# A change to a kernel

A Trainium2 kernel in Tile. Each change is traced through the code before it is run; then its result is given, and at the end why.

## The inputs

From the reference program:

~~~python
D_MODEL = 1024
BATCH = 1
SEQ = 1024
DEPTH = 1
D_CONV_BR = D_MODEL
CONV_A_WIDTH = 3
SSM_EXPAND = 2
D_SSM = SSM_EXPAND * D_MODEL
SSM_HEAD_DIM = 64
SSM_HEADS = D_SSM // SSM_HEAD_DIM
SSM_GROUPS = 4
HEADS_PER_GROUP = SSM_HEADS // SSM_GROUPS
SSM_STATE = 128
SSM_CONV_WIDTH = 4
SSM_CHUNK = 128
D_XBC = D_SSM + 2 * SSM_GROUPS * SSM_STATE
SPLIT_SIZES = (
    D_CONV_BR,
    D_CONV_BR,
    D_CONV_BR,
    D_CONV_BR,
    D_SSM,
    D_XBC,
    SSM_HEADS,
    D_MODEL,
    D_MODEL,
)
N_IN = sum(SPLIT_SIZES)
DEEPNORM_ALPHA = (2 * DEPTH) ** 0.25
DEEPNORM_BETA = (8 * DEPTH) ** -0.25
LN_EPS = 1e-5
RMS_EPS = 1e-5
DT_MIN = 1e-3
DT_MAX = 1e-1
A_INIT_MIN = 1.0
A_INIT_MAX = 16.0
kernel_name = "hybrid_shortconv_ssd_gated_merge_deepnorm"
_drawn_inputs = setup_inputs
def setup_inputs(seed: int = 0) -> dict:
    key = jax.random.key(seed)
    ks = jax.random.split(key, 20)
    f32 = jnp.float32
    nrm = lambda k, shape, s: jax.random.normal(k, shape, f32) * s
    x = jax.random.normal(ks[0], (BATCH, SEQ, D_MODEL), f32)
    ln_in_g = 1.0 + nrm(ks[1], (D_MODEL,), 0.02)
    ln_in_b = nrm(ks[2], (D_MODEL,), 0.02)
    w_in = nrm(ks[3], (DEPTH, D_MODEL, N_IN), D_MODEL ** -0.5)
    conv_a_w = nrm(ks[4], (DEPTH, CONV_A_WIDTH, D_CONV_BR), CONV_A_WIDTH ** -0.5)
    w_a_out = nrm(ks[5], (DEPTH, D_CONV_BR, D_MODEL), DEEPNORM_BETA * D_CONV_BR ** -0.5)
    conv_s_w = nrm(ks[6], (DEPTH, SSM_CONV_WIDTH, D_XBC), SSM_CONV_WIDTH ** -0.5)
    conv_s_b = nrm(ks[7], (DEPTH, D_XBC), 0.01)
    u = jax.random.uniform(ks[8], (DEPTH, SSM_HEADS), f32)
    dt0 = jnp.exp(u * (math.log(DT_MAX) - math.log(DT_MIN)) + math.log(DT_MIN))
    dt_bias = dt0 + jnp.log(-jnp.expm1(-dt0))
    a_log = jnp.log(jax.random.uniform(ks[9], (DEPTH, SSM_HEADS), f32, A_INIT_MIN, A_INIT_MAX))
    d_skip = 1.0 + nrm(ks[10], (DEPTH, SSM_HEADS), 0.1)
    norm_s_g = 1.0 + nrm(ks[11], (DEPTH, D_SSM), 0.02)
    w_s_out = nrm(ks[12], (DEPTH, D_SSM, D_MODEL), DEEPNORM_BETA * D_SSM ** -0.5)
    w_o = nrm(ks[13], (DEPTH, D_MODEL, D_MODEL), DEEPNORM_BETA * D_MODEL ** -0.5)
    ln_g = 1.0 + nrm(ks[14], (DEPTH, D_MODEL), 0.02)
    ln_b = nrm(ks[15], (DEPTH, D_MODEL), 0.02)
    return {"x": x, "ln_in_g": ln_in_g, "ln_in_b": ln_in_b, "w_in": w_in,
            "conv_a_w": conv_a_w, "w_a_out": w_a_out, "conv_s_w": conv_s_w, "conv_s_b": conv_s_b,
            "dt_bias": dt_bias, "a_log": a_log, "d_skip": d_skip, "norm_s_g": norm_s_g,
            "w_s_out": w_s_out, "w_o": w_o, "ln_g": ln_g, "ln_b": ln_b}
def setup_inputs(seed=0):
    import zlib
    import numpy as np
    out = dict(_drawn_inputs(seed))
    spreads = {}
    factors = {'conv_s_b': 8.0, 'd_skip': 4.519, 'norm_s_g': 8.0, 'ln_g': 2.878, 'ln_b': 2.865}
    for name, (base, spread) in spreads.items():
        noise = np.random.default_rng([zlib.crc32(name.encode()), seed]).standard_normal(out[name].shape)
        drawn = base * np.exp(spread * noise) if base else spread * noise
        out[name] = __import__('jax').numpy.asarray(drawn.astype(out[name].dtype))
    for name, factor in factors.items():
        out[name] = (out[name] * factor).astype(out[name].dtype)
    return out
~~~

## The kernel

This version passes the check below. Parts that the changes do not touch are left out, as marked.

~~~python
from contextlib import ExitStack
import concourse.bass as bass
import concourse.tile as tile
from concourse import mybir
from concourse._compat import with_exitstack
F32 = mybir.dt.float32
F32R = mybir.dt.float32r
AF = mybir.ActivationFunctionType
ALU = mybir.AluOpType
PSUM = bass.MemoryType.PSUM
P = 128
L = 1024
D = 1024
KT = D // P
HALF = 512
NCH = 8
H = 32
G = 4
HD = 64
HG = 4
ALPHA = 2.0 ** 0.25
EPS = 1e-5
T_U, T_B, T_C, T_ZA, T_ZS, T_X, T_BM, T_CM, T_GA, T_GS = 0, 8, 16, 24, 32, 48, 64, 68, 72, 80
C_CW, C_CB, C_CA, C_LG, C_LB, C_NG, C_D = 0, 96, 120, 144, 152, 160, 176
@with_exitstack
def trunk_kernel(ctx: ExitStack, tc: tile.TileContext, x, w_in, w_dt, w_a, w_s, w_o, par, con,
                 dt_bias, a_log, ln_in_g, ln_in_b, ln_g, ln_b, out):
    nc = tc.nc
    V, S, Gp, PE, SP = nc.vector, nc.scalar, nc.gpsimd, nc.tensor, nc.sync
    def dram(name, n):
        return [tc.dram_tile([P, L], F32, name=f"{name}{j}") for j in range(n)]
# ... lines 32 to 37 left out
    cst = ctx.enter_context(tc.tile_pool(name="cst", bufs=1))
    con_t = cst.tile([P, 512], F32, name="con_t")
    ident, upper, slow, ones = (con_t[:, i * P:(i + 1) * P] for i in range(4))
    par_t = cst.tile([P, 192], F32, name="par_t")
    def pc(col):
        return par_t[:, col:col + 1]
    eps_t = cst.tile([P, 1], F32, name="eps_t")
    V.memset(eps_t, EPS)
    mv_t = cst.tile([P, NCH, 2], F32, name="mv_t")
    rs_t = cst.tile([P, NCH], F32, name="rs_t")
    nb_t = cst.tile([P, NCH], F32, name="nb_t")
    dt_t = cst.tile([P, H, NCH], F32, name="dt_t")
    cum_t = cst.tile([P, H, NCH], F32, name="cum_t")
    dte_t = cst.tile([P, H, NCH], F32, name="dte_t")
    cdec_t = cst.tile([P, H, NCH], F32, name="cdec_t")
    def rsqrt(pool, r, v, n, tag):
        ve = pool.tile([P, n], F32, tag=tag + "a", name=tag + "a")
        q = pool.tile([P, n], F32, tag=tag + "b", name=tag + "b")
        S.activation(q, v, AF.Sqrt, bias=eps_t, scale=1.0)
        V.tensor_scalar(ve, v, EPS, -0.5, ALU.add, ALU.mult)
        V.reciprocal(r, q)
        if n == 1:
            V.scalar_tensor_tensor(q, r, ve, r, ALU.mult, ALU.mult)
        else:
            V.tensor_tensor(q, r, r, ALU.mult)
            V.tensor_tensor(q, q, ve, ALU.mult)
        V.scalar_tensor_tensor(r, q, 1.5, r, ALU.add, ALU.mult)
    def finish_stats(pool, st, mv, rs, nb, tag):
        V.bn_aggr(mv, st)
        rsqrt(pool, rs, mv[:, 1:2], 1, tag)
        V.scalar_tensor_tensor(nb, mv[:, 0:1], -1.0, rs, ALU.mult, ALU.mult)
    def sub_split(lo, full, hi, eng):
        return eng.tensor_tensor(lo, full, hi.bitcast(F32), ALU.subtract)
    def flat(t):
        return t.rearrange("p k f -> p (k f)")
    seen, behind = [None], {}
    def pin(keep):
        traced, new = nc.cur_bb.bb.instructions, []
        for ins in reversed(traced):
            if ins is seen[0]:
                break
            new.append(ins)
        seen[0] = traced[-1]
        for ins in reversed(new if keep else []):
            if ins.engine in behind:
                tc.add_manual_dep(ins, behind[ins.engine].name,
                                  mybir.DependencyInfo(mybir.DependencyClass.NoSync, mybir.DependencyReason.DATA),
                                  reason="pin")
            behind[ins.engine] = ins
    hp = tc.alloc_tile_pool(name="hp", bufs=1, side="right", reuse_waits="tile")
    ap = ctx.enter_context(tc.tile_pool(name="A", bufs=1, reuse_waits="tile"))
    pa = ctx.enter_context(tc.tile_pool(name="PA", bufs=1, space=PSUM, reuse_waits="tile"))
    est = tc.alloc_tile_pool(name="E", bufs=1, reuse_waits="tile")
    def unit(i, name):
        return hp.tile([P, 2, HALF], F32R, tag=f"q{i}", name=name)
    def full_unit(i, name):
        return hp.tile([P, L], F32, tag=f"q{i}", name=name)
    n_o = [0]
    def otile(name, i=None):
        if i is None:
            i = n_o[0] % 4
            n_o[0] += 1
        return ap.tile([P, L], F32, tag=f"O{i}", name=name)
    def cv(name):
        return ap.tile([P, L], F32, tag="cv", name=name, bufs=2)
    def rawt(name):
        return ap.tile([P, HALF], F32, tag="raw", name=name, bufs=8)
    def bank(tag, name):
        return pa.tile([P, HALF], F32, tag=tag, name=name, bufs={"U": 2, "yy": 2}.get(tag, 1))
    B = {}
    PLACE = {"t2": 0, "t1": 1, "t3": 2, "t4": 3}
    def b_unit(n, k):
        i = 4 * k + PLACE[n] if n in PLACE else 16 + 4 * ("b11", "b21", "b22").index(n) + k
        B[n, k] = unit(i, f"{n}_{k}")
        return B[n, k]
    POST = [16 + k for k in range(4)] + [20 + k for k in range(4)]
    POST += [4 * k + PLACE[n] for n in ("t2", "t1", "t3", "t4") for k in range(4)] + [24 + k for k in range(4)]
    PROD = {1: ("a11", "b11"), 2: ("a12", "b21"), 3: ("s4", "b22"), 4: ("a22", "t4"),
            5: ("s1", "t1"), 6: ("s2", "t2"), 7: ("s3", "t3")}
    def xp(i):
        return ("cv", T_X + 2 * i, T_X + 2 * i + 1)
    def zp(i):
        return ("zs", T_ZS + 2 * i, T_ZS + 2 * i + 1)
    conv_pairs = [(("uc", T_U + i, T_C + i), ("bz", T_B + i, T_ZA + i)) for i in range(KT)]
    gates = [("ga", T_GA + 2 * i, T_GA + 2 * i + 1) for i in range(4)]
    gates += [("gs", T_GS + 2 * i, T_GS + 2 * i + 1) for i in range(4)]
    EARLY = 3
    pairs = [zp(0), zp(1), gates[0], ("cv", T_BM, T_CM), xp(0), xp(1)]
    group_at = {0: len(pairs) - 1}
    for g in range(1, G):
        pairs += [("cv", T_BM + g, T_CM + g), *conv_pairs[2 * g - 2], xp(2 * g), zp(2 * g),
                  *(conv_pairs[2 * g - 1] if g < G - 1 else ()), xp(2 * g + 1), zp(2 * g + 1)]
        group_at[g] = len(pairs) - 1
    pairs += [gates[1], *conv_pairs[5], gates[2], *conv_pairs[6], gates[3], *conv_pairs[7], *gates[4:]]
    NP = len(pairs)
    assert NP == 44
    items = [("p", p, j) for j in (1, 2, 3, 6, 5, 7, 4) for p in range(EARLY)]
    late = None
    for p in range(EARLY, NP):
        items += [("p", p, 1)] + ([late] if late else []) + [("p", p, j) for j in (2, 6, 5, 7, 4)]
# ... lines 138 to 140 left out
    WAVE = 3
# ... lines 142 to 145 left out
    LA, LF = 3, 5
    START = 7 * EARLY
    raws, s1s, ops = {}, {}, {}
    def fetch_block(i, w):
        blocks = raws.setdefault(("p", i), {})
        k0 = (int(w[2]) - 1) * HALF
        blocks[w] = est.tile([P, HALF], F32, name=f"e{i}_{w}") if i < 2 else rawt(f"raw{i}_{w}")
        SP.dma_start(blocks[w], w_in[pairs[i][int(w[1])], :, k0:k0 + HALF])
    def fetch(n):
        if n >= len(items) or items[n][:2] in raws or items[n] in raws:
            return
        kind, i, j = items[n]
        if kind == "p":
            for w in ("a11", "a12", "a21", "a22"):
                fetch_block(i, w)
        else:
            r = rawt(f"raw_{kind}{i}_{j}")
            SP.dma_start(r, w_a[i, :, j * HALF:(j + 1) * HALF] if kind == "a" else
                         w_s[4 * i + j // 2, :, j % 2 * HALF:(j % 2 + 1) * HALF])
            raws[items[n]] = r
    def combine(p):
# ... lines 167 to 169 left out
        s1, s2 = (est.tile([P, HALF], F32, name=f"e{n}_{p}") if p < 2 and n == "s1" else
                  r["a11"] if p < 2 else ap.tile([P, HALF], F32, tag=n, name=f"{n}_{p}") for n in ("s1", "s2"))
        eng = V if p == 1 else Gp
        fs = [lambda: eng.tensor_tensor(s1, r["a21"], r["a22"], ALU.add),
              lambda: eng.tensor_tensor(s2, s1, r["a11"], ALU.subtract),
              lambda: eng.tensor_tensor(r["a21"], r["a11"], r["a21"], ALU.subtract)]
        if p < 2:
            fs = [fs[0], fs[2], fs[1]]
        for i, f in enumerate(fs):
            ins = q(eng, f) if p < EARLY else f()
            if p == 2 and i == 0:
                tc.add_manual_dep(ins.ins, b22_done[0].name,
                                  mybir.DependencyInfo(mybir.DependencyClass.Sync, mybir.DependencyReason.DATA), reason="later")
        s1s[p] = {"s1": s1, "s3": r["a21"], "s2": s2}
    def combine_last(p):
        if "s4" in s1s[p]:
            return
        a12 = raws["p", p]["a12"]
        eng = V if p < 2 else Gp
        f = lambda: eng.tensor_tensor(a12, a12, s1s[p]["s2"], ALU.subtract)
        q(eng, f) if p < EARLY else f()
        s1s[p]["s4"] = a12
    def source(n):
        kind, i, j = items[n]
        if kind != "p":
            return raws[items[n]]
        which = PROD[j][0]
        if which[0] == "s":
            combine(i)
            if which == "s4":
                combine_last(i)
            return s1s[i][which]
        return raws["p", i][which]
    his = {}
    def prep_hi(n, eng=None):
        if n >= len(items) or n in his:
            return
        fetch(n)
        src = source(n)
        kind, i, j = items[n]
        hi = his[n] = ap.tile([P, 4, P], F32R, tag="whi", name=f"whi{kind}{i}_{j}", bufs=LA + 1)
        if eng is None and 2 * EARLY <= n < START:
            q(S, lambda: S.activation(flat(hi), src, AF.Copy))
        elif eng is None:
            S.activation(flat(hi), src, AF.Copy)
        else:
            eng.tensor_copy(flat(hi), src)
    def prep_lo(n):
        if n >= len(items) or n in ops:
            return None
        kind, i, j = items[n]
        lo = ap.tile([P, 4, P], F32R, tag="wlo", name=f"wlo{kind}{i}_{j}", bufs=LA)
        ops[n] = his[n], lo
        return sub_split(flat(lo), source(n), flat(his[n]), V)
    def prep(n, eng=None):
        prep_hi(n, eng)
        return prep_lo(n)
# ... lines 227 to 230 left out
    def load_rows(s):
        xt = full_unit(s, f"x{s}")
        SP.dma_start(xt, x[s * P:(s + 1) * P, :])
        xs.append(xt)
# ... lines 235 to 255 left out
    wdt = est.tile([P, KT, 2 * H], F32R, name="wdt")
# ... lines 257 to 259 left out
    last = {}
    def q(eng, f):
        if eng in last:
            with tc.issue_after(last[eng].ins):
                ins = f()
        else:
            ins = f()
        last[eng] = ins
        return ins
    lst = {}
    def stats(s, i):
        if i == 0:
            lst[s] = cst.tile([P, 2, 6], F32, tag="lst", name=f"lst{s}", bufs=2)
        q(V, lambda: V.bn_stats(lst[s][:, i, :], xs[s][:, i * HALF:(i + 1) * HALF]))
        if i == 1:
            q(V, lambda: V.bn_aggr(mv_t[:, s, :], lst[s]))
    def factors(s, between=lambda: None):
        ss = slice(s, s + 2)
        ve, r0 = (cst.tile([P, 2], F32, tag=f"ln{i}", name=f"ln{i}_{s}") for i in range(2))
        r = rs_t[:, ss]
        q(S, lambda: S.activation(r0, mv_t[:, ss, 1], AF.Sqrt, bias=eps_t, scale=1.0))
        q(V, lambda: V.tensor_scalar(ve, mv_t[:, ss, 1], EPS, -0.5, ALU.add, ALU.mult))
        between()
        q(V, lambda: V.reciprocal(r, r0))
        q(V, lambda: V.tensor_tensor(r0, r, r, ALU.mult))
        q(V, lambda: V.tensor_tensor(r0, r0, ve, ALU.mult))
        q(V, lambda: V.scalar_tensor_tensor(r, r0, 1.5, r, ALU.add, ALU.mult))
        q(V, lambda: V.scalar_tensor_tensor(nb_t[:, ss], mv_t[:, ss, 0], -1.0, r, ALU.mult, ALU.mult))
    def norm(s, eng):
        xt, r, nb = xs[s], rs_t[:, s:s + 1], nb_t[:, s:s + 1]
        if eng is V:
            q(V, lambda: V.tensor_scalar(xt, xt, r, nb, ALU.mult, ALU.add))
        else:
            q(S, lambda: S.activation(xt, xt, AF.Identity, bias=nb, scale=r))
    hf = [{}, {}]
    def evac(hf_i, k, ps):
        if k % 4 not in hf[hf_i]:
            hf[hf_i][k % 4] = full_unit(8 + 2 * (k % 4) + hf_i, f"hf{hf_i}{k % 4}")
        full = hf[hf_i][k % 4][:, k // 4 * HALF:(k // 4 + 1) * HALF]
        q(S, lambda: S.activation(full, ps, AF.Identity, bias=pc(C_LB + k), scale=pc(C_LG + k)))
        name = {(0, 0): "b11", (0, 1): "b21", (1, 1): "b22"}.get((hf_i, k // 4))
        if name:
            u = b_unit(name, k % 4)
            q(V, lambda: V.tensor_copy(u[:, 0, :], full))
            q(V, lambda: sub_split(u[:, 1, :], full, u[:, 0, :], V))
    for s in (0, 1):
        stats(s, 0)
        stats(s, 1)
    trs = [bank(t, f"tr0{i}") for i, t in enumerate(("U", "cx", "yy", "yy", "U", "c4", "tr", "st"))]
    factors(0, lambda: stats(2, 0))
    norm(0, S)
# ... lines 311 to 316 left out
    norm(2, S)
    Gp.tensor_copy(wdt[:, :, 0:H], wdt_raw)
    Gp.tensor_tensor(wdt[:, :, H:], wdt_raw, wdt[:, :, 0:H].bitcast(F32), ALU.subtract)
    with tc.issue_after(last[V].ins):
        last[V] = prep(0, V)
    combine(0)
    for s in (0, 1, 3, 2):
        for k in range(KT):
            q(PE, lambda: PE.transpose(trs[k][:, s % 4 * P:(s % 4 + 1) * P], xs[s][:, k * P:(k + 1) * P], ident))
        for i in range(4 if s == 1 else 0):
            q(PE, lambda: PE.matmul(trs[7][:, 256:HALF], lhsT=warm[:, :P], rhs=warm[:, :256], start=True, stop=True))
    for k in range(KT):
        evac(0, k, trs[k])
# ... lines 330 to 343 left out
    def second_half(ks, tags):
        trs = {k: bank(t, f"tr1{k}") for k, t in zip(ks, tags)}
        for k in ks:
            for s in (4, 5, 7, 6):
                q(PE, lambda: PE.transpose(trs[k][:, s % 4 * P:(s % 4 + 1) * P], xs[s][:, k * P:(k + 1) * P], ident))
        for k in ks:
            evac(1, k, trs[k])
    def lower_quarter():
        combine_last(0)
        prep_hi(2 * EARLY)
        combine(1)
        q(V, lambda: prep_lo(2 * EARLY))
        second_half((4, 5, 6, 7), ("c4", "tr", "st", "cx"))
        b22_done.append(last[V].ins)
        combine_last(1)
        prep_hi(2 * EARLY + 1)
        q(V, lambda: prep_lo(2 * EARLY + 1))
    def upper_quarter():
        second_half((0, 1, 2, 3), ("cx", "st", "cx", "st"))
        prep_hi(2 * EARLY + 2)
    def quarter_sums():
        for k in range(4):
            b11, b21 = hf[0][k][:, :HALF], hf[0][k][:, HALF:]
            b12, b22 = hf[1][k][:, :HALF], hf[1][k][:, HALF:]
            tt = cv(f"t12_{k}"), cv(f"t34_{k}")
            t = {"t1": tt[0][:, :HALF], "t2": tt[0][:, HALF:], "t3": tt[1][:, :HALF], "t4": tt[1][:, HALF:]}
            V.tensor_tensor(t["t1"], b12, b11, ALU.subtract)
            V.tensor_tensor(t["t2"], b22, t["t1"], ALU.subtract)
            V.tensor_tensor(t["t3"], b22, b12, ALU.subtract)
            V.tensor_tensor(t["t4"], b21, t["t2"], ALU.subtract)
            for n in ("t2", "t1", "t3", "t4"):
                u = b_unit(n, k)
                S.activation(u[:, 0, :], t[n], AF.Copy)
                sub_split(u[:, 1, :], t[n], u[:, 0, :], V)
    def dt_project(hf_i):
        dps = bank("c4", f"dps{hf_i}")
        steps = [(k, "b11") for k in range(4)] + ([(k, "t1") for k in range(4)] if hf_i else [])
        steps += [(k, "b22" if hf_i else "b21") for k in range(4, KT)]
        for i, (k, n) in enumerate(steps):
            u = B[n, k % 4]
            PE.matmul(dps[:2 * H, :], lhsT=wdt[:, k, :], rhs=u[:, 0, :], start=(i == 0), stop=False)
            PE.matmul(dps[:2 * H, :], lhsT=wdt[:, k, :], rhs=u[:, 1, :], start=False, stop=(i == len(steps) - 1))
        S.activation(dT[hf_i][:2 * H, :], dps[:2 * H, :], AF.Copy)
    w4 = []
    def dt_turn():
        trd = bank("tr", "trd")
        trd3 = trd.rearrange("p (c h) -> p c h", c=NCH)
        for c in range(NCH):
            PE.transpose(trd3[:, c, :], dT[c // 4][:2 * H, c % 4 * P:(c % 4 + 1) * P], ident[:2 * H, :2 * H])
        w4.append(cv("w4").rearrange("p (i h c) -> p i h c", i=4, h=H))
        v = w4[0][:, 0]
        S.activation(v, trd3[:, :, 0:H].rearrange("p c h -> p h c"), AF.Copy)
        V.tensor_tensor(v, v, trd3[:, :, H:].rearrange("p c h -> p h c"), ALU.add)
        V.tensor_tensor(v, v, db_t.unsqueeze(2).to_broadcast([P, H, NCH]), ALU.add)
    def dt_steps():
# ... lines 399 to 401 left out
        S.activation(e, v, AF.Abs)
        S.activation(e, e, AF.Exp, bias=0.0, scale=-1.0)
        S.activation(al_t, al_t, AF.Exp)
        yield
        V.tensor_scalar(s1, e, 2.0, None, ALU.add)
        V.reciprocal(s2, s1)
        V.tensor_tensor(s1, e, s2, ALU.mult)
# ... lines 409 to 411 left out
        for i, d in enumerate((13, 11, 9, 7, 5, 3, 1)):
            V.tensor_tensor(e, e, s2, ALU.mult)
            V.tensor_scalar(e, e, 2.0 / d, None, ALU.add)
            if i % 2:
                yield
        V.tensor_tensor(e, e, s1, ALU.mult)
        V.tensor_scalar(v, v, 0.0, None, ALU.max)
        V.tensor_tensor(dt_t, v, e, ALU.add)
        V.scalar_tensor_tensor(s1, dt_t, -1.0, al_t.unsqueeze(2).to_broadcast([P, H, NCH]), ALU.mult, ALU.mult)
        yield
        yield
        pc1, pc2 = bank("tr", "pc1"), bank("st", "pc2")
        PE.matmul(pc1[:, 0:256], lhsT=upper, rhs=s1f, start=True, stop=True)
        PE.matmul(pc1[:, 256:512], lhsT=slow, rhs=s1f, start=True, stop=True)
# ... lines 426 to 430 left out
        for i in range(2):
            PE.transpose(pc2[:, 256 + i * P:256 + (i + 1) * P], cumf[:, i * P:(i + 1) * P], ident)
        ce = cv("ceT")
        cT, eT = (ce[:, i * 256:(i + 1) * 256].rearrange("p (i l) -> p i l", i=2) for i in range(2))
        V.tensor_copy(cT.rearrange("p i l -> p (i l)"), pc2[:, 256:512])
        S.activation(eT.rearrange("p i l -> p (i l)"), pc2[:, 256:512], AF.Exp)
        yield
        for i in range(2):
            rows = slice(i * 16, (i + 1) * 16)
            SP.dma_start(cum_d[rows, :].rearrange("h (c l) -> (h c) l", c=NCH), cT[:, i, :])
            SP.dma_start(ecum_d[rows, :].rearrange("h (c l) -> (h c) l", c=NCH), eT[:, i, :])
        yield
    kept, taken = {}, set()
    def take(p, o1, o2):
        kind, ta, tb = pairs[p]
        if kind == "uc":
            i = ta - T_U
            def scale():
                kept[i] = cv(f"acc{i}")
                S.activation(kept[i], o1, AF.Copy, scale=pc(C_CA + 3 * i + 2))
            def conv():
                acc = kept[i]
                for d in (1, 2):
                    V.scalar_tensor_tensor(acc[:, d:], o1[:, :L - d], pc(C_CA + 3 * i + 2 - d), acc[:, d:], ALU.mult, ALU.add)
# ... lines 455 to 457 left out
            def first():
                V.tensor_tensor(o1, o1, kept.pop(i), ALU.mult)
                S.activation(o2, o2, AF.Silu)
            steps = [first, lambda: V.tensor_tensor(o2, o2, o1, ALU.mult), lambda: SP.dma_start(ya_d[i], o2)]
        elif kind == "cv":
            o = {}
            def bias(t, r):
                j = t - T_X
                o[t] = cv(f"cv{t}")
                S.activation(o[t], r, AF.Identity, bias=pc(C_CB + j), scale=pc(C_CW + 4 * j + 3))
            def tap(t, r, d):
                c = C_CW + 4 * (t - T_X) + 3 - d
                V.scalar_tensor_tensor(o[t][:, d:], r[:, :L - d], pc(c), o[t][:, d:], ALU.mult, ALU.add)
            def close(t):
                j = t - T_X
                S.activation(o[t], o[t], AF.Silu)
                S.dma_start(xg_d[j // 4][:, j % 4, :] if j < 16 else bc_d[(j - 16) % 4][:, (j - 16) // 4, :], o[t])
            steps = [lambda: bias(ta, o1), lambda: (tap(ta, o1, 1), bias(tb, o2)), lambda: tap(ta, o1, 2),
                     lambda: tap(ta, o1, 3), lambda: (tap(tb, o2, 1), close(ta)), lambda: tap(tb, o2, 2),
                     lambda: tap(tb, o2, 3), lambda: close(tb)]
        else:
            def gate(t, r):
                S.activation(r, r, AF.Silu if kind == "zs" else AF.Sigmoid)
                S.dma_start({"zs": lambda: zs_d[(t - T_ZS) // 4][:, (t - T_ZS) % 4, :], "ga": lambda: sga_d[t - T_GA],
                             "gs": lambda: sgs_d[t - T_GS]}[kind](), r)
# ... lines 483 to 487 left out
        else:
            for d, f in enumerate(steps):
                later.setdefault(now[0] + d, []).append(f)
    later, now = {}, [0]
    sd = {}
    XT, ZS, BC, EM, YT, XD, XW, CB, BS, ST = ({} for _ in range(10))
    def srows(g, c):
        return slice(c * P, (c + 1) * P)
    def s_load(n):
        g, c = divmod(n, NCH)
        cs = srows(g, c)
        for i in range(2):
            EM[n, i] = sd["p"].tile([P, HG, P], F32, tag="em", name=f"em{n}_{i}", bufs=4)
            h0 = 8 * g + 4 * i
            SP.dma_start(EM[n, i], cum_d[h0:h0 + HG, cs].partition_broadcast(P))
        BC[n] = sd["p"].tile([P, 2, P], F32, tag="bc", name=f"bc{n}", bufs=2)
        SP.dma_start(BC[n], bc_d[g][:, :, cs])
    def s_load_x(n):
        g, c = divmod(n, NCH)
        XT[n] = sd["p"].tile([P, 4, P], F32, tag="x", name=f"xT{n}", bufs=2)
        SP.dma_start(XT[n], xg_d[g][:, :, srows(g, c)])
    def s_load_y(n):
        g, c = divmod(n, NCH)
        YT[n] = sd["p"].tile([P, 4, P], F32, tag="y", name=f"y{n}", bufs=2)
        if c > 0:
            for i in range(2):
                src = ecum_d[8 * g:8 * g + 8, srows(g, c)].rearrange("(t i) l -> i t l", i=2)[i]
                SP.dma_start(YT[n][i * HD:(i + 1) * HD], src.partition_broadcast(HD))
    def s_load_z(n):
        g, c = divmod(n, NCH)
        ZS[n] = sd["p"].tile([P, 4, P], F32, tag="z", name=f"z{n}", bufs=1)
        SP.dma_start(ZS[n], zs_d[g][:, :, srows(g, c)])
    def s_decay(n, i):
        g, c = divmod(n, NCH)
        em = EM[n, i]
        for h in range(HG):
            S.activation(em[:, h, :], em[:, h, :], AF.Relu, bias=cum_t[:, 8 * g + 4 * i + h, c:c + 1], scale=-1.0)
        for j in range(2 if i else 0):
            S.activation(EM[n, j], EM[n, j], AF.Exp, bias=0.0, scale=-1.0)
    def s_turn(n, i):
        g, c = divmod(n, NCH)
        ps = bank("tr", f"tr{n}_{i}")
        for t in range(2):
            PE.transpose(ps[:, t * P:(t + 1) * P], XT[n][:, 2 * i + t, :], ident)
        hs = slice(8 * g + 4 * i, 8 * g + 4 * i + HG)
        if i == 0:
            if c < NCH - 1:
                PE.transpose(ps[:, 256:384], BC[n][:, 0, :], ident)
            PE.matmul(ps[:, 384:512], lhsT=BC[n][:, 0, :], rhs=BC[n][:, 1, :], start=True, stop=True)
            CB[n] = sd["p"].tile([P, P], F32, tag="cb", name=f"cb{n}", bufs=1)
            V.tensor_tensor(CB[n], ps[:, 384:512], upper, ALU.mult)
            if c < NCH - 1:
                BS[n] = sd["p"].tile([P, P], F32, tag="bs", name=f"bs{n}", bufs=2)
                S.activation(BS[n], ps[:, 256:384], AF.Copy)
        xd = sd["p"].tile([P, HG, HD], F32, tag="xd", name=f"xd{n}_{i}", bufs=2)
        V.tensor_tensor(xd, ps[:, 0:256].rearrange("p (h d) -> p h d", h=HG),
                        dt_t[:, hs, c].unsqueeze(2).to_broadcast([P, HG, HD]), ALU.mult)
        XD[n, i] = xd
    def s_mask(n):
        for i in range(2):
            V.tensor_tensor(EM[n, i], EM[n, i], CB[n].unsqueeze(1).to_broadcast([P, HG, P]), ALU.mult)
    def s_weigh(n):
        g, c = divmod(n, NCH)
        for i in range(2 if c < NCH - 1 else 0):
            hs = slice(8 * g + 4 * i, 8 * g + 4 * i + HG)
            xw = XW[n, i] = sd["p"].tile([P, HG, HD], F32, tag="xw", name=f"xw{n}_{i}", bufs=2)
            Gp.tensor_tensor(xw, XD[n, i], dte_t[:, hs, c].unsqueeze(2).to_broadcast([P, HG, HD]), ALU.mult)
    YA, YB, NS_ = {}, {}, {}
    def s_main(n):
        g, c = divmod(n, NCH)
        YA[n] = bank("yy", f"ya{n}")
        if c > 0:
            YB[n] = bank("yy", f"yb{n}")
            for t in range(4):
                PE.matmul(YB[n][:, t * P:(t + 1) * P], lhsT=ST[g][:, t * P:(t + 1) * P], rhs=BC[n][:, 1, :],
# ... lines 563 to 568 left out
        if c < NCH - 1:
            st = bank("st", f"st{n}")
            for i in range(2):
                PE.matmul(st[:, i * 256:(i + 1) * 256], lhsT=BS[n], rhs=XW[n, i].rearrange("p h d -> p (h d)"),
                          start=True, stop=True)
            if c == 0:
                ST[g] = sd["p"].tile([P, HALF], F32, tag="S", name=f"S{g}", bufs=1)
                S.activation(ST[g], st, AF.Copy)
            else:
                s3 = ST[g].rearrange("p (h d) -> p h d", h=8)
                Gp.tensor_tensor(s3, s3, cdec_t[:, 8 * g:8 * g + 8, c].unsqueeze(2).to_broadcast([P, 8, HD]), ALU.mult)
                NS_[n] = st
    def s_state(n):
        if n in NS_:
            g = n // NCH
            V.tensor_tensor(ST[g], NS_[n], ST[g], ALU.add)
    def s_rows(n):
        g, c = divmod(n, NCH)
        y = YT[n].rearrange("p t l -> p (t l)")
        if c > 0:
            V.tensor_tensor(y, YB[n], y, ALU.mult)
            V.tensor_tensor(y, YA[n], y, ALU.add)
        else:
            S.activation(y, YA[n], AF.Copy)
    def s_gate(n):
        g, c = divmod(n, NCH)
        y = YT[n]
        for t in range(4):
            V.scalar_tensor_tensor(y[:, t, :], XT[n][:, t, :], pc(C_D + 4 * g + t), y[:, t, :], ALU.mult, ALU.add)
    def s_gate_z(n):
        V.tensor_tensor(YT[n], YT[n], ZS[n], ALU.mult)
    def s_square(n):
        S.activation(ZS[n], YT[n], AF.Square)
    def s_fold(n):
        z = ZS[n]
        Gp.tensor_tensor(z[:, 0:2, :], z[:, 0:2, :], z[:, 2:4, :], ALU.add)
        Gp.tensor_tensor(z[:, 0, :], z[:, 0, :], z[:, 1, :], ALU.add)
    def s_store(n):
        g, c = divmod(n, NCH)
        SP.dma_start(gat_d[g][:, :, srows(g, c)], YT[n])
    MS, RR = {}, {}
    def s_sum(n):
        g, c = divmod(n, NCH)
        if c == 0:
            MS[g] = cst.tile([P, NCH], F32, tag="ms", name=f"ms{g}")
        ps = bank("tr", f"trs{n}")
        PE.matmul(ps[:, 256:257], lhsT=ZS[n][:, 0, :], rhs=ones[:, 0:1], start=True, stop=True)
        S.activation(MS[g][:, c:c + 1], ps[:, 256:257], AF.Copy, scale=1.0 / 512.0)
        if c == NCH - 1:
            RR[g] = cst.tile([P, NCH], F32, tag="rr", name=f"rr{g}")
            rsqrt(cst, RR[g], MS[g], NCH, "rq")
    def s_root(n):
        g, c = divmod(n, NCH)
        if c == NCH - 1:
            ps = bank("tr", f"trr{g}")
            PE.transpose(ps[:NCH, 256:384], RR[g], ident)
            row = sd["p"].tile([NCH, P], F32, tag="row", name=f"row{g}", bufs=1)
            S.activation(row, ps[:NCH, 256:384], AF.Copy)
            SP.dma_start(rst_d[g].squeeze(0).rearrange("(c p) -> c p", p=P), row)
    NS = G * NCH
    micro = []
    def stage(*fs):
        fs = [f for f in fs if f[1] < NS]
        if fs:
            micro.append((max(f[1] for f in fs) // NCH, fs))
    stage((s_load, 0), (s_load_x, 0))
    stage((s_load, 1), (s_load_x, 1), (s_load_y, 0))
# ... lines 636 to 640 left out
    for n in range(NS):
# ... lines 642 to 647 left out
        stage((s_sum, n), (s_store, n))
    stage((lambda n: None, NS - 1))
    stage((s_root, NS - 1))
    def start_post():
        sd["p"].release()
        xp_ = sd["x"] = tc.alloc_tile_pool(name="X", bufs=1, reuse_waits="tile")
        for k in range(KT):
            r = xtile(k % 7, f"ya{k}")
            SP.dma_start(r, ya_d[k])
            ya_raw[k] = r
    def turn_ya(k):
        halves("a", k, ya_raw[k], (2 * k, 2 * k + 1), eng=Gp)
    def xtile(i, name, dt=F32, shape=(P, L)):
        return sd["x"].tile(list(shape), dt, tag=f"x{i}", name=name)
    ya_raw, Y, sga, M, WO, sy = {}, {}, {}, {}, {}, {}
    def post_unit(i, name):
        return unit(POST[i], name) if i < 28 else xtile(i - 28, name, F32R, (P, 2, HALF))
    def halves(s, k, src, places, rest_later=False, eng=None):
        parts = [src[:, hf_i * HALF:(hf_i + 1) * HALF] for hf_i in range(2)]
        us = [post_unit(i, f"{s}_{k}{hf_i}") for hf_i, i in enumerate(places)]
        for hf_i in range(2):
            Y[s, k, hf_i] = us[hf_i]
            S.activation(us[hf_i][:, 0, :], parts[hf_i], AF.Copy)
        def rests():
            for u, part, e in zip(us, parts, (V, eng or V)):
                sub_split(u[:, 1, :], part, u[:, 0, :], e)
        if rest_later:
            later.setdefault(now[0] + 1, []).append(rests)
        else:
            rests()
    YP = list(range(16, 32)) + list(range(16))
    GT = [("x", 4), ("x", 5), ("x", 6), ("o", 2), ("o", 3)]
    rb_t = {}
    def place(where, name):
        kind, i = where
        return xtile(i, name) if kind == "x" else otile(name, i) if kind == "o" else cv(name)
    def prep_y(t):
        g, k = divmod(t, 4)
        if k == 0:
            rb_t[g] = cv(f"rb{g}")
            SP.dma_start(rb_t[g], rst_d[g].squeeze(0).partition_broadcast(P))
        rb = rb_t[g]
        y = place(GT[t % 5], f"gt{t}")
        SP.dma_start(y, gat_d[g][:, k, :])
        def work():
            V.scalar_tensor_tensor(y, y, pc(C_NG + t), rb, ALU.mult, ALU.mult)
            halves("y", t, y, YP[2 * t:2 * t + 2], True)
        later.setdefault(now[0] + 1, []).append(work)
    n_bank = [0]
    def pbank(name):
        n_bank[0] += 1
        return bank(("U", "cx", "yy", "tr", "U", "c4", "yy", "st")[n_bank[0] % 8], name)
    def mm3(ps, hi, lo, k, u, start, stop):
        PE.matmul(ps, lhsT=hi[:, k, :], rhs=u[:, 0, :], start=start, stop=False)
        PE.matmul(ps, lhsT=hi[:, k, :], rhs=u[:, 1, :], start=False, stop=False)
        PE.matmul(ps, lhsT=lo[:, k, :], rhs=u[:, 0, :], start=False, stop=stop)
    hcols = (slice(0, HALF), slice(HALF, L))
    abank = {}
    a0, s0 = item_at["a", 0, 0], item_at["s", 0, 0]
# ... lines 707 to 709 left out
    SG = [("x", 5), ("x", 6), ("x", 4), ("c", 0), ("c", 0), ("o", 2), ("o", 3), ("o", 1)]
    gy_at = {s0 + 5: 0, s0 + 7: 1, s0 + 9: 2}
    for j in range(WAVE, KT):
        gy_at[item_at["s", 1 if j == KT - 1 else 0, j]] = j
    def item_a(j, kh, hi, lo):
        if kh == 0:
            sga[j] = otile(f"sga{j}", j % 2)
            SP.dma_start(sga[j], sga_d[j])
        for hf_i in range(2):
            if kh == 0:
                abank[hf_i] = pbank(f"p_wa{j}_{hf_i}")
            for k in range(4):
                mm3(abank[hf_i], hi, lo, k, Y["a", 4 * kh + k, hf_i], kh == 0 and k == 0, kh == 1 and k == 3)
        if kh == 1:
            banks = dict(abank)
            def gate():
                for hf_i in range(2):
                    V.tensor_tensor(sga[j][:, hcols[hf_i]], banks[hf_i], sga[j][:, hcols[hf_i]], ALU.mult)
            sums.setdefault(now[0] + 1, []).append(gate)
            later.setdefault(now[0] + 2, []).append(lambda: SP.dma_start(yag_d[j], sga[j]))
    gy = {}
    def load_gy(j):
        M[j] = place(SG[j], f"sg{j}")
        SP.dma_start(M[j], sgs_d[j])
        gy[j] = otile(f"yg{j}", j % 2 if j < KT - 1 else 0)
        SP.dma_start(gy[j], yag_d[j])
    def split_m(j, hf_i, u):
        part = M[j][:, hcols[hf_i]]
        M[j, hf_i] = u
        S.activation(u[:, 0, :], part, AF.Copy)
        sub_split(u[:, 1, :], part, u[:, 0, :], V)
    raw_wo = {}
    def load_wo(k, hf_i):
        raw_wo[k, hf_i] = rawt(f"raw_wo{k}_{hf_i}")
        SP.dma_start(raw_wo[k, hf_i], w_o[k, :, hcols[hf_i]])
    def split_wo(k, hf_i, u, eng=None):
        WO[k, hf_i] = u
        r = raw_wo.pop((k, hf_i))
        S.activation(u[:, 0, :], r, AF.Copy)
        sub_split(u[:, 1, :], r, u[:, 0, :], eng or V)
    norm_t, res = {}, {}
    def load_norm(n, where, src):
        t = norm_t[n] = post_unit_f(*where, n)
        SP.dma_start(t, src.partition_broadcast(P))
    def post_unit_f(kind, i, name):
        return full_unit(POST[i], name) if kind == "q" else place((kind, i), name)
    RES = [("q", 2), ("q", 3), ("o", 0), ("o", 3), ("o", 1)]
    def load_res(s):
        r = res[s] = post_unit_f(*RES[s % 5], f"res{s}")
        SP.dma_start(r, x[s * P:(s + 1) * P, :])
    def residual(s):
        r = res[s]
        S.activation(r, r, AF.Identity, bias=nb_t[:, s:s + 1], scale=rs_t[:, s:s + 1])
        Gp.tensor_tensor(r, r, norm_t["ag"], ALU.mult)
        Gp.tensor_tensor(r, r, norm_t["ab"], ALU.add)
    def item_s(g, j, hi, lo):
        if g == 0:
            sy[j] = [pbank(f"p_ws{j}_{i}") for i in range(2)]
        ps = sy[j]
        for hf_i in range(2):
            for k in range(4):
                mm3(ps[hf_i], hi, lo, k, Y["y", 4 * g + k, hf_i], g == 0 and k == 0, g == G - 1 and k == 3)
        def evac():
            for hf_i in range(2):
                sl = hcols[hf_i]
                V.tensor_tensor(M[j][:, sl], ps[hf_i], M[j][:, sl], ALU.mult)
                V.tensor_tensor(M[j][:, sl], M[j][:, sl], gy[j][:, sl], ALU.add)
                if j == KT - 1:
                    split_m(j, hf_i, post_unit(31 if hf_i == 0 else 15, f"m{j}_{hf_i}"))
        if g == G - 1:
            if j == KT - 1:
                evac()
            else:
                sums.setdefault(now[0] + 1, []).append(evac)
        if j == KT - 1:
            if g < 2:
                for k in range(4 * g, 4 * g + 4):
                    load_wo(k, 0)
            else:
                for k in range(4 * (g - 2), 4 * (g - 2) + 4):
                    load_wo(k, 1)
            if g == 1:
                for k in range(4):
                    split_m(k, 0, post_unit(16 + k, f"m{k}_0"))
                    split_wo(k, 0, post_unit(20 + k, f"wo{k}_0"))
            if g == 2:
                for k in range(4):
                    if k < 3:
                        split_m(4 + k, 0, post_unit(24 + k, f"m{4 + k}_0"))
                    split_wo(4 + k, 0, post_unit(27 + k, f"wo{4 + k}_0"))
            if g == 3:
                for n, i, src in (("ag", 0, ln_in_g), ("ab", 1, ln_in_b)):
                    load_norm(n, ("q", i), src)
                for t in range(2):
                    load_res(t)
                for k in range(4):
                    split_wo(k, 1, post_unit(4 + k, f"wo{k}_1"))
    U, C4, O = {}, {}, {}
    EBANK = {(0, 1): "U", (1, 1): "yy", (2, 1): "yy", (0, 2): "cx", (1, 2): "U", (2, 2): "cx",
             (0, 3): "c4", (1, 3): "tr", (2, 3): "st", (0, 5): "cx", (1, 5): "tr", (2, 5): "st",
             (0, 4): "cx", (1, 4): "tr", (2, 4): "st"}
    def item_p(p, j, hi, lo):
        early = p < EARLY
        if j == 1:
            U[p] = bank(EBANK[p, 1] if early else "U", f"pU{p}")
            O[p] = [otile(f"oa{p}") if p != 2 else est.tile([P, L], F32, name="oa2"), None]
        if O[p][1] is None and (j == 7 or early and j == 5):
            O[p][1] = otile(f"ob{p}") if p != 2 else est.tile([P, L], F32, name="ob2")
        if j in (1, 6, 7):
            ps = U[p]
        elif early:
            ps = bank(EBANK[p, j], f"p{j}_{p}")
        elif j in (5, 3):
            if j == 5:
                C4[p] = bank("c4", f"p4_{p}")
            ps = C4[p]
        else:
            ps = bank("cx", f"p{j}_{p}")
        bn = PROD[j][1]
        for k in range(4):
# ... lines 830 to 839 left out
        def add(out, psum, more):
            f = lambda: V.tensor_tensor(out, psum, more, ALU.add)
            if early:
                f()
            else:
                sums.setdefault(now[0] + 1, []).append(f)
# ... lines 846 to 878 left out
    for n, (kind, i, j) in enumerate(items):
# ... lines 880 to 891 left out
        else:
            prep_hi(n + LA)
            prep_lo(n + LA - 1)
        hi, lo = ops.pop(n)
        ops[n] = None
        if kind == "p":
            item_p(i, j, hi, lo)
            if n == 2 * EARLY - 1:
                dt_project(0)
# ... lines 901 to 908 left out
            if n == START - 1:
                est.release()
                sd["p"] = tc.alloc_tile_pool(name="S", bufs=1, reuse_waits="tile")
        elif kind == "a":
            item_a(i, j, hi, lo)
            if i == 0 and j == 0:
                turn_ya(6)
                turn_ya(7)
        else:
            item_s(i, j, hi, lo)
        for t in y_at.get(n, ()):
            prep_y(t)
        if n in gy_at:
            load_gy(gy_at[n])
        if n == START - 1:
            dt_work = dt_steps()
        if n >= START and dt_work is not None and n != first_cv:
            if next(dt_work, "done") == "done":
                dt_work = None
        for f in sums.pop(n, ()):
            f()
        for f in later.pop(n, ()):
            f()
        if kind == "p" and n >= START:
            if micro:
                if group_at[micro[0][0]] in taken:
                    for f, *a in micro.pop(0)[1]:
                        f(*a)
                if not micro:
                    start_post()
            if i == NP - 1 and j in (2, 6, 5, 7, 4, 3):
                assert not micro
                turn_ya((2, 6, 5, 7, 4, 3).index(j))
        pin(n >= START)
    for n in norm_t.values():
        S.activation(n, n, AF.Copy, scale=ALPHA)
    residual(0)
    for k in range(4, KT):
        split_wo(k, 1, post_unit(4 + k, f"wo{k}_1"))
    residual(1)
    load_res(2)
    for k, i in enumerate((12, 13, 14, 33, 34, 32)):
        split_m(k, 1, post_unit(i, f"m{k}_1"))
    split_m(6, 1, ap.tile([P, 2, HALF], F32R, tag="cv", name="m6_1", bufs=2))
    load_norm("lg", ("c", 0), ln_g)
    load_norm("lb", ("o", 2), ln_b)
    residual(2)
    lg, lb = norm_t["lg"], norm_t["lb"]
    st = {}
    def project(s, i, lo, n):
        sl = slice(lo, lo + n)
        ps = pbank(f"p_wo{s}_{i}")[:, :n]
        for k in range(KT):
            mh, ml = (M[k, s // 4][:, v, s % 4 * P:(s % 4 + 1) * P] for v in range(2))
            w = WO[k, lo // HALF]
            cols = slice(lo % HALF, lo % HALF + n)
            PE.matmul(ps, lhsT=mh, rhs=w[:, 0, cols], start=(k == 0), stop=False)
            PE.matmul(ps, lhsT=mh, rhs=w[:, 1, cols], start=False, stop=False)
            PE.matmul(ps, lhsT=ml, rhs=w[:, 0, cols], start=False, stop=(k == KT - 1))
        V.tensor_tensor(res[s][:, sl], ps, res[s][:, sl], ALU.add)
        V.bn_stats(st[s][:, i, :], res[s][:, sl])
    def norm_out(s, n):
        last_row = s == NCH - 1
        r = res[s]
        mv = cst.tile([P, 2], F32, tag="mv", name=f"mv{s}", bufs=2)
        rs, nb = (cst.tile([P, 1], F32, tag="w" + n_, name=f"{n_}{s}", bufs=2) for n_ in ("rs", "nb"))
        finish_stats(cst, st[s][:, :n, :], mv, rs, nb, "lo")
        cut = 832 if last_row else 0
        if last_row:
            V.scalar_tensor_tensor(r[:, :cut], r[:, :cut], mv[:, 0:1], lg[:, :cut], ALU.subtract, ALU.mult)
            V.scalar_tensor_tensor(r[:, :cut], r[:, :cut], rs, lb[:, :cut], ALU.mult, ALU.add)
            S.dma_start(out[s * P:(s + 1) * P, :cut], r[:, :cut])
        sl = slice(cut, D)
        S.activation(r[:, sl], r[:, sl], AF.Identity, bias=nb, scale=rs)
        Gp.tensor_tensor(r[:, sl], r[:, sl], lg[:, sl], ALU.mult)
        Gp.tensor_tensor(r[:, sl], r[:, sl], lb[:, sl], ALU.add)
        SP.dma_start(out[s * P:(s + 1) * P, sl], r[:, sl])
    for s in range(NCH):
        if s != 1:
            st[s] = cst.tile([P, 3, 6], F32, tag="st", name=f"st{s}", bufs=2)
        if s == 0:
            st[1] = cst.tile([P, 3, 6], F32, tag="st", name="st1", bufs=2)
            for i in range(2):
                for t in range(2):
                    project(t, i, i * HALF, HALF)
        elif s == NCH - 1:
            for i, (lo, n) in enumerate(((0, 512), (512, 256), (768, 256))):
                project(s, i, lo, n)
        elif s > 1:
            for i in range(2):
                project(s, i, i * HALF, HALF)
        if s + 3 < NCH:
            load_res(s + 3)
        norm_out(s, 3 if s == NCH - 1 else 2)
        if s + 3 < NCH:
            residual(s + 3)
        pin(True)
    sd["x"].release()
# ... lines 1007 to 1012 left out
    def tiles(m):
        k, n = m.shape
        return m.reshape(k // P, P, n // P, P).transpose(2, 1, 0, 3).reshape(n // P, P, k)
    def cols(m):
        return m.reshape(-1, P).T
# ... lines 1018 to 1040 left out
def kernel(**inputs):
    import numpy as _np
    import concourse.bacc as _bacc
    import concourse.tile as _tile
    from concourse import mybir as _mybir
    from concourse.bass_utils import run_bass_kernel_spmd as _run
    nc = _bacc.Bacc("TRN2", target_bir_lowering=False, num_devices=1)
    arrays, args = {}, []
    for name, a in _layout(inputs).items():
        a = _np.ascontiguousarray(a)
        arrays[f"in_{name}_dram"] = a
        args.append(nc.dram_tensor(f"in_{name}_dram", a.shape, _mybir.dt.from_np(a.dtype), kind="ExternalInput").ap())
    args.append(nc.dram_tensor("out_0_dram", (L, D), F32, kind="ExternalOutput").ap())
# ... lines 1054 to 1058 left out
~~~

## The check

Each version is built for the chip and then run in the instruction-level simulator with its race detector on. The run must end, and the outputs must be finite and agree with the reference within bounds. A version can fail by a data race, a semaphore race, a deadlock, NaN or inf, wrong values, a read of memory that it has not written, or a refusal by the build. The simulator fills memory that was never written with NaN and refuses most reads of bytes that still belong to an earlier tile. Tile gives a tile its slot at its first write; tiles of one tag take their slots in the order in which the code first writes them, while other ready work may be reordered; a deadlock over slots is found when the kernel is built.

## Change 1, to the kernel above

~~~diff
--- before.py
+++ after.py
@@ -62,10 +62,6 @@
             V.tensor_tensor(q, r, r, ALU.mult)
             V.tensor_tensor(q, q, ve, ALU.mult)
         V.scalar_tensor_tensor(r, q, 1.5, r, ALU.add, ALU.mult)
-    def finish_stats(pool, st, mv, rs, nb, tag):
-        V.bn_aggr(mv, st)
-        rsqrt(pool, rs, mv[:, 1:2], 1, tag)
-        V.scalar_tensor_tensor(nb, mv[:, 0:1], -1.0, rs, ALU.mult, ALU.mult)
     def sub_split(lo, full, hi, eng):
         return eng.tensor_tensor(lo, full, hi.bitcast(F32), ALU.subtract)
     def flat(t):
@@ -362,19 +358,25 @@
         second_half((0, 1, 2, 3), ("cx", "st", "cx", "st"))
         prep_hi(2 * EARLY + 2)
     def quarter_sums():
+        b11, b21, b12, b22 = ([hf[i][k][:, j * HALF:(j + 1) * HALF] for k in range(4)] for i in range(2) for j in range(2))
+        tt = [cv(f"t2_{i}") for i in range(2)]
+        t2 = [tt[k // 2][:, k % 2 * HALF:(k % 2 + 1) * HALF] for k in range(4)]
+        def split(n, k, src):
+            u = b_unit(n, k)
+            q(S, lambda: S.activation(u[:, 0, :], src, AF.Copy))
+            q(V, lambda: sub_split(u[:, 1, :], src, u[:, 0, :], V))
         for k in range(4):
-            b11, b21 = hf[0][k][:, :HALF], hf[0][k][:, HALF:]
-            b12, b22 = hf[1][k][:, :HALF], hf[1][k][:, HALF:]
-            tt = cv(f"t12_{k}"), cv(f"t34_{k}")
-            t = {"t1": tt[0][:, :HALF], "t2": tt[0][:, HALF:], "t3": tt[1][:, :HALF], "t4": tt[1][:, HALF:]}
-            V.tensor_tensor(t["t1"], b12, b11, ALU.subtract)
-            V.tensor_tensor(t["t2"], b22, t["t1"], ALU.subtract)
-            V.tensor_tensor(t["t3"], b22, b12, ALU.subtract)
-            V.tensor_tensor(t["t4"], b21, t["t2"], ALU.subtract)
-            for n in ("t2", "t1", "t3", "t4"):
-                u = b_unit(n, k)
-                S.activation(u[:, 0, :], t[n], AF.Copy)
-                sub_split(u[:, 1, :], t[n], u[:, 0, :], V)
+            q(V, lambda: V.tensor_tensor(b11[k], b12[k], b11[k], ALU.subtract))
+            q(V, lambda: V.tensor_tensor(t2[k], b22[k], b11[k], ALU.subtract))
+            split("t2", k, t2[k])
+        for k in range(4):
+            split("t1", k, b11[k])
+        for k in range(4):
+            q(V, lambda: V.tensor_tensor(b12[k], b22[k], b12[k], ALU.subtract))
+            split("t3", k, b12[k])
+        for k in range(4):
+            q(V, lambda: V.tensor_tensor(b21[k], b21[k], t2[k], ALU.subtract))
+            split("t4", k, b21[k])
     def dt_project(hf_i):
         dps = bank("c4", f"dps{hf_i}")
         steps = [(k, "b11") for k in range(4)] + ([(k, "t1") for k in range(4)] if hf_i else [])
@@ -526,7 +528,7 @@
             S.activation(EM[n, j], EM[n, j], AF.Exp, bias=0.0, scale=-1.0)
     def s_turn(n, i):
         g, c = divmod(n, NCH)
-        ps = bank("tr", f"tr{n}_{i}")
+        ps = bank(("tr", "yy")[i], f"tr{n}_{i}")
         for t in range(2):
             PE.transpose(ps[:, t * P:(t + 1) * P], XT[n][:, 2 * i + t, :], ident)
         hs = slice(8 * g + 4 * i, 8 * g + 4 * i + HG)
@@ -620,7 +622,7 @@
     def s_root(n):
         g, c = divmod(n, NCH)
         if c == NCH - 1:
-            ps = bank("tr", f"trr{g}")
+            ps = bank("st", f"trr{g}")
             PE.transpose(ps[:NCH, 256:384], RR[g], ident)
             row = sd["p"].tile([NCH, P], F32, tag="row", name=f"row{g}", bufs=1)
             S.activation(row, ps[:NCH, 256:384], AF.Copy)
@@ -746,7 +748,8 @@
         WO[k, hf_i] = u
         r = raw_wo.pop((k, hf_i))
         S.activation(u[:, 0, :], r, AF.Copy)
-        sub_split(u[:, 1, :], r, u[:, 0, :], eng or V)
+        wo_done[0] = sub_split(u[:, 1, :], r, u[:, 0, :], eng or V).ins
+    wo_done = [None]
     norm_t, res = {}, {}
     def load_norm(n, where, src):
         t = norm_t[n] = post_unit_f(*where, n)
@@ -760,7 +763,10 @@
     def residual(s):
         r = res[s]
         S.activation(r, r, AF.Identity, bias=nb_t[:, s:s + 1], scale=rs_t[:, s:s + 1])
-        Gp.tensor_tensor(r, r, norm_t["ag"], ALU.mult)
+        ins = Gp.tensor_tensor(r, r, norm_t["ag"], ALU.mult)
+        if s == 0:
+            tc.add_manual_dep(ins.ins, wo_done[0].name,
+                              mybir.DependencyInfo(mybir.DependencyClass.Sync, mybir.DependencyReason.DATA), reason="later")
         Gp.tensor_tensor(r, r, norm_t["ab"], ALU.add)
     def item_s(g, j, hi, lo):
         if g == 0:
@@ -942,9 +948,9 @@
         pin(n >= START)
     for n in norm_t.values():
         S.activation(n, n, AF.Copy, scale=ALPHA)
-    residual(0)
     for k in range(4, KT):
         split_wo(k, 1, post_unit(4 + k, f"wo{k}_1"))
+    residual(0)
     residual(1)
     load_res(2)
     for k, i in enumerate((12, 13, 14, 33, 34, 32)):
@@ -972,14 +978,16 @@
         r = res[s]
         mv = cst.tile([P, 2], F32, tag="mv", name=f"mv{s}", bufs=2)
         rs, nb = (cst.tile([P, 1], F32, tag="w" + n_, name=f"{n_}{s}", bufs=2) for n_ in ("rs", "nb"))
-        finish_stats(cst, st[s][:, :n, :], mv, rs, nb, "lo")
-        cut = 832 if last_row else 0
+        cut = 704 if last_row else 0
+        sl = slice(cut, D)
+        V.bn_aggr(mv, st[s][:, :n, :])
+        rsqrt(cst, rs, mv[:, 1:2], 1, "lo")
+        V.scalar_tensor_tensor(nb, mv[:, 0:1], -1.0, rs, ALU.mult, ALU.mult)
+        S.activation(r[:, sl], r[:, sl], AF.Identity, bias=nb, scale=rs)
         if last_row:
             V.scalar_tensor_tensor(r[:, :cut], r[:, :cut], mv[:, 0:1], lg[:, :cut], ALU.subtract, ALU.mult)
             V.scalar_tensor_tensor(r[:, :cut], r[:, :cut], rs, lb[:, :cut], ALU.mult, ALU.add)
             S.dma_start(out[s * P:(s + 1) * P, :cut], r[:, :cut])
-        sl = slice(cut, D)
-        S.activation(r[:, sl], r[:, sl], AF.Identity, bias=nb, scale=rs)
         Gp.tensor_tensor(r[:, sl], r[:, sl], lg[:, sl], ALU.mult)
         Gp.tensor_tensor(r[:, sl], r[:, sl], lb[:, sl], ALU.add)
         SP.dma_start(out[s * P:(s + 1) * P, sl], r[:, sl])
~~~

### Trace

1. The hunks, in order.
 a. `finish_stats` is deleted; its three lines move into `norm_out`.
 b. `quarter_sums` is rewritten: results go in place into the `hf` tiles, only t2 uses two `cv` tiles, all work goes through `q` on S and V, and the units (`q0` to `q15`) are made in the order all t2, all t1, all t3, all t4.
 c. `s_turn` takes PSUM tag `yy` when i is 1, `tr` when i is 0.
 d. `s_root` takes tag `st` in place of `tr`.
 e. `split_wo` records its last instruction in `wo_done`.
 f. `residual(0)` adds a Sync dependency from its first GpSimd multiply to `wo_done[0]`.
 g. `residual(0)` moves behind the four `split_wo(k, 1, ...)` calls.
 h. `norm_out` inlines the statistics, sets `cut` to 704 and issues the S activation ahead of the V operations.

2. Hunk a: is a deleted name still called? The printed use was in `norm_out`, and hunk h replaces it with `V.bn_aggr`, `rsqrt(cst, rs, mv[:, 1:2], 1, "lo")` and the `nb` line, with the same operands. Nothing is lost in the printed lines.

3. Hunk b, the algebra. The generator runs i outside and j inside, giving (0,0), (0,1), (1,0), (1,1), bound to `b11, b21, b12, b22`. `evac` writes `hf[hf_i][k % 4][:, k // 4 * HALF:...]`, so (0,1) is the upper columns of `hf[0]`, which was b21 before. Then t1 = b12 - b11 in b11's bytes, t2 = b22 - t1 in `cv`, t3 = b22 - b12 in b12's bytes after b12 was last read for t1, and t4 = b21 - t2. The values match the former formulas, if the instructions can run. The lambdas run at once inside `q`, so the late binding of `k` and `u` does no harm.

4. Hunk b, legality and `cv`. The V subtractions that form t1 to t4 read and write SBUF FP32, and exact in-place operands have the same access pattern. The page on VectorE warns of partial overlap only, and here output and input coincide. `cv` has bufs=2 and two tiles, `t2_0` and `t2_1`; each is 1024 wide, k // 2 picks the tile and k % 2 the half. Both live until the t4 loop, and no other `cv` tile is requested inside the function. That part fits.

5. Hunk b, the slots. The `hp` pool has bufs=1, so each tag `q{i}` has one slot. `full_unit(8 + 2 * (k % 4) + hf_i, ...)` gives:
 hf[0][0] = q8, hf[1][0] = q9, hf[0][1] = q10, hf[1][1] = q11, hf[0][2] = q12, hf[1][2] = q13, hf[0][3] = q14, hf[1][3] = q15.
 `b_unit` gives `4 * k + PLACE[n]` with t2:0, t1:1, t3:2, t4:3:
 t2 in q0, q4, q8, q12; t1 in q1, q5, q9, q13; t3 in q2, q6, q10, q14; t4 in q3, q7, q11, q15.
 `load_rows` places row tile s on q{s}; the printed transposes use s from 0 to 7, so q0 to q7 hold rows, last read in this phase by `second_half`.

6. Hunk b, what the old loop did with that. At k = 0 it read hf[0][0] and hf[1][0] fully into `cv` tiles, and wrote q0 to q3. At k = 1 it read q10 and q11 and wrote q4 to q7. At k = 2 it wrote q8 to q11, whose owners hf[.][0] and hf[.][1] had no reader left. At k = 3 the four subtractions read q14 and q15 (hf[.][3]) before the units q12 to q15 were written. Every release lay behind in program order.

7. Hunk b, the new first loop. k = 0: V writes b11[0] in q8, t2[0] in `cv`, then `split("t2", 0, ...)` writes q0. The row tile there is finished. k = 1: the same with q10 and unit q4. These two trips close.
 k = 2: V writes b11[2] in q12 and t2[2], then `split("t2", 2, ...)` asks for q8 and does `q(S, lambda: S.activation(u[:, 0, :], src, AF.Copy))`. Is q8 free? Its owner hf[0][0] still holds t1_0 in its lower half and b21[0] in its upper half.

8. The later readers of hf[0][0]. `split("t1", 0, b11[0])` reads it on S and on V in the second loop. `V.tensor_tensor(b21[0], b21[0], t2[0], ALU.subtract)` and `split("t4", 0, b21[0])` access it in the fourth loop. The release of a tile depends on all its accessors, so q8 is handed to `t2_2` only after those.

9. Could the scheduler run those readers first? Without `q`, t1_0 (unit q1) depends on nothing from `t2_2`, so it could. But `q` traces every call under `tc.issue_after(last[eng].ins)`, an edge from the new instruction to the preceding one on that engine. The S chain is: copy t2_2, copy t2_3, copy t1_0, and so on. So S's copy for t1_0 must issue after the S copy for t2_2, which waits for q8, which waits for that same t1_0 copy. That is a cycle on S alone. V has the same: the subtraction for `t2_2` comes ahead of the one for `t1_0`, and reads the high part that S cannot write.

10. Does anything break the cycle? The chain edges are NoSync, so they cost no semaphore, but they still fix the order on the engine. The tag is shared by `unit` and `full_unit` in the same pool, both as `f"q{i}"`, with no second slot. `PLACE` and the index in `evac` are untouched by the diff. At k = 3 the same holds with q12, held by hf[0][2] (t1_2 and b21[2] pending). The caller of `quarter_sums` lies in left-out lines, but the function runs its loops whole, so its place does not matter to the cycle.

11. Hunks c and d, briefly. `ps` for i = 1 uses columns 0 to 255 only, as the transposes are t = 0, 1. Tag `yy` has two banks shared with YA and YB of `s_main`, which is partly left out, as is the stage order. `trr` uses 256:384 of bank `st`, shape [8, 128]. PE transposes and S and V readers are legal for PSUM; the slot order there is not fully visible.

12. Hunks e to h. `wo_done` is assigned in the function body before any call of `split_wo` in the main loop, so the closure finds it. At `residual(0)` it names the subtraction for k = 7, traced earlier, so the edge points backward. In `norm_out`, the S activation covers columns 704 to 1023 and V columns 0 to 703, disjoint; `rs`, `nb` and `mv` are written first, and GpSimd touches SBUF only.

13. Weighing. The cycle over q8 needs no timing and comes at the third trip of the first loop: the slot's release waits on instructions pinned behind the instruction that needs the slot. Slot deadlocks are found while the kernel is built, so this comes before any simulated value. The doubt left over `yy` is only possible, and later. The forecast is a deadlock reported at the build.

Verdict before the run: it deadlocks (chance of passing: 4 in 100).

### Result

The version deadlocked.

~~~text
DeadlockException: Deadlock detected!
Tile t2_2_639 (needed by I-640, InstActivation from kernel.py::366) is waiting for a slot of tag 'q8' of pool 'hp' (bufs=1); all of that tag's slots are held by hf00_286.
If the tiles on a line above must be live at the same time, raise bufs= for their tag or give some of them another tag.
  line 1062, in kernel: with _tile.TileContext(nc) as tc:
~~~

## Trying a fix

Steps 7 to 9 found this: t2_2_639 is the unit whose S copy, I-640, wants q8, held by hf00_286 until pinned later reads. Moving t2 alone would leave t3 and t4 stuck likewise, so a repair needs new places and sources for both.

~~~diff
--- before.py
+++ after.py
@@ -102,11 +102,11 @@
         return pa.tile([P, HALF], F32, tag=tag, name=name, bufs={"U": 2, "yy": 2}.get(tag, 1))
     B = {}
-    PLACE = {"t2": 0, "t1": 1, "t3": 2, "t4": 3}
+    PLACE = {"t2": range(4), "t1": range(4, 8), "t3": range(9, 16, 2), "t4": range(8, 16, 2)}
     def b_unit(n, k):
-        i = 4 * k + PLACE[n] if n in PLACE else 16 + 4 * ("b11", "b21", "b22").index(n) + k
+        i = PLACE[n][k] if n in PLACE else 16 + 4 * ("b11", "b21", "b22").index(n) + k
         B[n, k] = unit(i, f"{n}_{k}")
         return B[n, k]
     POST = [16 + k for k in range(4)] + [20 + k for k in range(4)]
-    POST += [4 * k + PLACE[n] for n in ("t2", "t1", "t3", "t4") for k in range(4)] + [24 + k for k in range(4)]
+    POST += [PLACE[n][k] for n in ("t2", "t1", "t3", "t4") for k in range(4)] + [24 + k for k in range(4)]
     PROD = {1: ("a11", "b11"), 2: ("a12", "b21"), 3: ("s4", "b22"), 4: ("a22", "t4"),
             5: ("s1", "t1"), 6: ("s2", "t2"), 7: ("s3", "t3")}
@@ -373,9 +373,9 @@
             split("t1", k, b11[k])
         for k in range(4):
-            q(V, lambda: V.tensor_tensor(b12[k], b22[k], b12[k], ALU.subtract))
-            split("t3", k, b12[k])
+            q(V, lambda: V.tensor_tensor(b11[k], b22[k], b12[k], ALU.subtract))
+            split("t3", k, b11[k])
         for k in range(4):
-            q(V, lambda: V.tensor_tensor(b21[k], b21[k], t2[k], ALU.subtract))
-            split("t4", k, b21[k])
+            q(V, lambda: V.tensor_tensor(t2[k], b21[k], t2[k], ALU.subtract))
+            split("t4", k, t2[k])
     def dt_project(hf_i):
         dps = bank("c4", f"dps{hf_i}")
~~~

t2 and t1 take q0 to q7, whose rows are finished. t3 in b11's bytes ends hf[1][k] before its slot takes the t3 unit; t4 in `cv` ends hf[0][k] likewise. Sixteen places stay distinct, no tile is added, and POST keeps each index on the same named unit. The main risk is a second slot deadlock over `yy`, since the stage order for `s_turn` is left out. A pass is likelier than not. Chance of passing: 70 in 100.

The patched version passed the check.

The pass confirms that the new places and sources cure the deadlock; hunks c to h were not tested alone, and nothing ran on a chip. The patch writes t3 over t1 instead of over b12, and t4 over t2 in `cv` instead of over b21, so both `cv` tiles now stay live through the t4 splits. In the cause, "Moving t2 alone would leave t3 and t4 stuck likewise" omits t1 and is wrong about t4. t1_2 would want q9, held by hf[1][0] until the split of t3_0, which is pinned behind it. t4_2 and t4_3 want q11 and q15, whose owners hf[1][1] and hf[1][3] end with the earlier t3 splits, so t4 would not itself be stuck. It needs a new source because the patch puts its units in the slots of hf[0][k], which hold b21. The patch moves t1 too. The `yy` risk, a guess at left-out stages, did not show.

## Why change 1 failed

The builder's rule decides: a tag with bufs=1 has one slot, and the old tile's release waits for all its accessors. If a read among them is pinned on its engine behind the new tile's first write, no order exists. The former loop was protected because the subtractions for each k ended the reads of its `hf` tiles, and units took those tiles' slots only afterwards.

On a chip. The build stops while the instructions are being ordered, so no program exists and nothing reaches a chip.

The trace in hindsight. The forecast was right: steps 7 to 9 decided it. Step 12 has one false statement: "the S activation covers columns 704 to 1023 and V columns 0 to 703" holds only for the last row tile; for the other seven `cut` is 0, so the S activation covers columns 0 to 1023 and the two V operations on those columns are skipped. Step 5 has another: it says that q0 to q7 were last read by `second_half`, but `second_half` reads only row tiles 4 to 7, and in the printed lines row tiles 0 to 3 were last read by the earlier transposes over `(0, 1, 3, 2)`. Those rows are finished either way, so the forecast does not change. Step 11 left the bank tags `yy` and `st` open, resting on the partly left-out `s_main` and stage list. The patched version keeps those lines and passed, so they did not fail there.

To carry over. When a loop that finishes one index at a time is split into several loops pinned to engine order, list for each slot that changes owner the old tile's accesses, and check that none of them is forced, by engine order or by data, behind the new tile's first write.
